# Two adaptively modulated layers with MLA/differential attention, matrix-memory mixing and gated feed-forward

A Trainium2 kernel in Tile, and a series of changes to it. Each change is traced through the code, then its result is given.

The kernel runs 640 tokens as five tiles of 128 through two layers: layer 0 mixes with latent and differential attention, layer 1 with a gated recurrent state, and each ends in `ffn7`, which forms its input products from seven block products per unit. Weights come over the SP queue by `wload`, each load chained behind the previous one through `loads`; steps 2 and 4 of a unit add a second block by `G.dma_start`. They are split by `wprep` into a high and a low part on ScalarE and VectorE and multiplied on TensorE, with `live` refilled up to `NW[0]`. Beside this, `ada_gen` makes the modulation rows `vecs`, all but rows 0 and 1 of layer 0, in 80 blocks, 32 for layer 0 and 48 for layer 1. Each block loads one weight tile and takes two `ada_dot` steps against `cB[0]` and `cB[1]`, advanced in halves from points scattered over the code. Slots of the tagged pools and the dependencies on each tile order the engines.

## The inputs

The reference program's inputs, by name, type and shape:

~~~text
x_prompt: float32 [1, 128, 1024]
x_sample: float32 [1, 512, 1024]
cache_mla_ckv: float32 [1, 1, 128, 128]
cache_mla_krope: float32 [1, 1, 128, 32]
cache_diff_k: float32 [1, 1, 4, 128, 128]
cache_diff_v: float32 [1, 1, 4, 128, 128]
state_mlstm_C: float32 [1, 1, 2, 8, 64, 128]
state_mlstm_n: float32 [1, 1, 2, 8, 64]
state_mlstm_m: float32 [1, 1, 2, 8]
c: float32 [1, 1024]
c_ctx: float32 [1024]
w_ada: float32 [2, 1024, 6144]
b_ada: float32 [2, 6144]
g_mix: float32 [2, 1024]
g_ffn: float32 [2, 1024]
w_ffn_in: float32 [2, 1024, 5632]
w_ffn_out: float32 [2, 2816, 1024]
w_in_ab: float32 [1, 1024, 1952]
g_q_lora: float32 [1, 256]
g_kv_lora: float32 [1, 128]
w_uq: float32 [1, 256, 768]
w_ukv: float32 [1, 128, 1024]
diff_lambda: float32 [1, 4, 64]
g_diff_subln: float32 [1, 128]
w_out_ab: float32 [1, 1024, 1024]
w_in_c: float32 [1, 1024, 3104]
b_gate_c: float32 [1, 32]
g_mlstm: float32 [1, 128]
w_out_c: float32 [1, 1024, 1024]
g_final: float32 [1024]
~~~

## The kernel

This version passes the check below. Parts that the changes do not touch are left out, as marked.

~~~python
import math
from contextlib import contextmanager
import numpy as np
import concourse.bass as bass
import concourse.tile as tile
from concourse import mybir
F32 = mybir.dt.float32
F32R = mybir.dt.float32r
BF16 = mybir.dt.bfloat16
AF = mybir.ActivationFunctionType
ALU = mybir.AluOpType
AX = mybir.AxisListType
PSUM = bass.MemoryType.PSUM
NT = 5
TOK = 640
EPS = 1e-6
LAM_INIT = 0.8 - 0.6 * math.exp(-0.3 * 0)
SCALE_A = 96.0 ** -0.5
SCALE_B = 64.0 ** -0.5
ACT_SET = "natural_log_exp_and_others"
ADA_IN = [0, 0, 0, 2, 2, 2, 2, 2, 1, 1, 1, 0, 0]
ADA_VO = [1, 0, 1, 1]
ADA_MLA = {1: 1, 2: 1, 3: 1, 4: 1, 5: 1, 6: 1, 9: 1, 11: 1, 13: 1, 14: 1, 16: 1, 19: 1, 21: 1, 24: 2, 26: 1, 28: 1, 29: 1, 31: 1, 33: 1, 34: 1, 36: 1, 38: 1}
PARTS = [8, 1, 3, 2, 5, 4, 7, 6]
BACK_MLA = {1: 0, 4: 2, 5: 5, 8: 1}
BACK_DIFF = {1: 0, 2: 0, 3: 1, 4: 2, 5: 3, 6: 3, 7: 4, 8: 1}
MAX_BACK = 5
KEY_STACKS = {2: [(0, 0), (0, 1), (1, 0)], 10: [(1, 1)], 11: [(2, 0)], 15: [(2, 1), (3, 0)], 17: [(3, 1)], 16: [(4, 0)], 26: [(4, 1)]}
MERGED_T = {(3, 3): [(2, 1), (4, 1)], (2, 2): [(1, 1)], (1, 3): [(0, 0), (0, 1)], (2, 0): [(1, 0)], (3, 2): [(2, 0), (3, 0), (4, 0)]}
ATT_END = [('begin', 0), ('begin', 2), ('begin', 1), ('step', 4), ('step', 1), ('begin', 3), ('step', 2), ('T', 3), ('step', 0), ('step', 3)]
HEAD_STEP = [('last', -2), ('state', -1), ('scores', 0), ('out0', -1), ('keys', 0), ('weights', 0), ('out1', -1), ('out3', -1), ('pair', 1), ('out2', -1), ('out4', -1), ('decay', 1)]
LOOP_OUT = {(7, 'scores'): [('begin', 0)], (6, 'out3'): [('T', 2)], (7, 'out1'): [('T', 3)], (8, 'out0'): [('T', 4)], (8, 'weights'): [('begin', 1)], (6, 'keys'): [('T', 0)], (6, 'out4'): [('T', 1)], (8, 'out2'): [('begin', 2)], (8, 'decay'): [('begin', 3)]}
OUT_ORDER = [4, 0, 2, 1, 3]
GROUPS7 = [(0, 6), (6, 12), (12, 18), (18, 22)]
ORDER7 = [4, 0, 1, 2, 3]
def order7(l, d0, d1):
    us = range(d0 // 2, d1 // 2)
    steps = [(u, n) for u in us for n in range(7)]
    if l == 1 and d0 == 0:
        first = [(0, 0), (0, 1), (1, 0)]
        steps = first + [s for s in steps if s not in first]
    return steps
def build(tc, nc, A):
    from contextlib import ExitStack
    with ExitStack() as ctx:
        _build(ctx, tc, nc, A)
def _build(ctx, tc, nc, A):
    V, S, G, PE, SP = nc.vector, nc.scalar, nc.gpsimd, nc.tensor, nc.sync
    pool = lambda name, bufs, **kw: ctx.enter_context(tc.tile_pool(name=name, bufs=bufs, **kw))
    cp = pool("cp", 1)
    Lp = pool("Lp", 5)
    Wp = pool("Wp", 5)
    Tp = pool("Tp", 7)
    sp = pool("sp", 11)
# ... lines 55 to 57 left out
    xs_dram = dp.tile([TOK, 1024], F32, name="xs_dram", tag="xs")
    xa_dram = [dp.tile([TOK, 1024], F32, name=f"xa_dram{l}", tag=f"xa{l}") for l in range(2)]
    m_dram = dp.tile([64, TOK], F32, name="m_dram", tag="md")
    e_dram = dp.tile([64, 512], F32, name="e_dram", tag="ed")
    cnt = [0]
    def nm(s):
        cnt[0] += 1
        return f"{s}_{cnt[0]}"
    def L(name, dt=F32):
        return Lp.tile([128, 5160], dt, name=nm(name), tag="L")
    def T(cols, name="t", dt=F32):
        return Tp.tile([128, cols], dt, name=nm(name), tag="t")
    def ts(cols, name="ts", dt=F32):
        return sp.tile([128, cols], dt, name=nm(name), tag="ts", bufs=6)
    def sm(cols=1):
        return sp.tile([128, cols], F32, name=nm("s"), tag=f"s{cols}")
    def u1(name="u1"):
        return u1p.tile([128, 512], F32, name=nm(name), tag="u1")
    def u2(name="u2"):
        return u2p.tile([128, 2, 512], F32, name=nm(name), tag="u2")
    def gate_slot(name):
        return cp.tile([128, 2, 1024], F32, name=nm(name), tag="gate")
# ... lines 80 to 82 left out
    ones = cp.tile([128, 1], F32, name="ones")
    eps = cp.tile([128, 1], F32, name="eps")
    V.memset(eps, EPS)
    V.memset(ones, 1.0)
    lnb = cp.tile([128, 1], F32, name="lnb")
    V.memset(lnb, math.log(1.0 - LAM_INIT))
    cT = cp.tile([128, 2, 8], F32, name="cT")
    SP.dma_start(cT, A["cT"])
    ident = cp.tile([128, 128], F32, name="ident")
    SP.dma_start(ident, A["ident"])
    bT = cp.tile([128, 2, 6, 8], F32, name="bT")
    gT = cp.tile([128, 2, 2, 8], F32, name="gT")
    def sigmoid(out, src):
        S.activation(out, src, AF.Exp, scale=-1.0)
        S.activation(out, out, AF.Ln, bias=ones[0:out.shape[0]])
        S.activation(out, out, AF.Exp, scale=-1.0)
    cs = cp.tile([128, 2, 8], F32, name="cs")
# ... lines 100 to 103 left out
    cB = [cp.tile([128, 1024], F32, name=f"cB{c}", tag=f"cB{c}") for c in range(2)]
    vecs = [cp.tile([128, 6, 8, 2], F32, name=f"vecs{l}") for l in range(2)]
    neglam = cp.tile([128, 1], F32, name="neglam")
    def wspecs():
        def chunk(src, nkc):
            for u in range(nkc // 2):
                yield src[:, 2 * u:2 * u + 2, :]
# ... lines 111 to 132 left out
    NW = [5]
    HELD = 5
    specs = wspecs()
    raws = []
    ready = []
    own7 = [None]
    live = [0]
    loads = []
    def load(raw, src):
        if loads:
            with tc.issue_after(loads[-1]):
                i = SP.dma_start(raw, src)
        else:
            i = SP.dma_start(raw, src)
        loads[:] = [i.ins]
    def wload():
        src = next(specs, None)
        if src is None:
            return False
        live[0] += 1
        if isinstance(src, tuple):
            st, step = src
            first, second = {0: ((0, 0), None), 1: ((0, 1), None), 2: ((1, 0), (1, 1)), 4: ((1, 0), (0, 0)), 6: ((1, 1), None)}.get(step, (None, None))
            if first:
                u = st["n"]
                if step > 1 or st["n"] + st["l"] == 0 or (st["l"], u, step) == (1, 1, 0):
                    raw = Wp.tile([128, 2, 4, 128], F32, name=nm("wr"), tag="raw", bufs=4)
                elif u == 0:
                    raw = cp.tile([128, 2, 4, 128], F32, name=nm("wr"), tag=f"cB{step}")
                else:
                    place = 2 * (u % 2) + step
                    if own7[0] is None:
                        own7[0] = L("own")
                    raw = own7[0][:, place * 1024:(place + 1) * 1024].rearrange("p (d k c) -> p d k c", d=2, c=128)
                st[step] = raw
                load(raw, st["u"][first])
                if second:
                    G.dma_start(raw, st["u"][second], accum_op=ALU.add)
            raws.append(src)
            return True
        raw = Wp.tile(list(src.shape), F32, name=nm("wr"), tag="raw", bufs=4)
        load(raw, src)
        raws.append(raw)
        return True
    def wprep(n=99):
        for _ in range(min(n, len(raws))):
            if n == 99 and live[0] - len(raws) >= HELD:
                break
            raw = raws.pop(0)
            if isinstance(raw, tuple):
                st, step = raw
                if step == 3:
                    V.tensor_tensor(out=st[0], in0=st[0], in1=st[2], op=ALU.add)
                    V.tensor_tensor(out=st[1], in0=st[1], in1=st[0], op=ALU.add)
                raw = st[{3: 0, 5: 1}.get(step, step)]
            hi = Wp.tile(list(raw.shape), F32R, name=nm("whi"), tag="hi")
            lo = Wp.tile(list(raw.shape), F32R, name=nm("wlo"), tag="lo")
            S.copy(hi, raw)
            V.tensor_tensor(out=lo, in0=raw, in1=hi.bitcast(F32), op=ALU.subtract)
            ready.append((hi, lo))
    def wfill(limit=None):
        while live[0] < (limit or NW[0]) and wload():
            wprep()
    def take():
        if not ready:
            wprep(1)
        if not ready:
            wfill(live[0] + 1)
        return ready.pop(0)
    def done(n=1, prep=True):
        live[0] -= n
        if prep:
            wprep()
            wfill()
        else:
            while live[0] < NW[0] and wload():
                pass
    def ada_fin(l, j, ms):
        dst = vecs[l][:, j, ms, :]
        ln = ms.stop - ms.start
        V.tensor_tensor(out=dst, in0=dst, in1=bT[:, l, j, ms].unsqueeze(2).to_broadcast([128, ln, 2]), op=ALU.add)
        if j in (1, 4):
            g = gT[:, 0 if j == 1 else 1, l, ms].unsqueeze(2).to_broadcast([128, ln, 2])
            V.scalar_tensor_tensor(out=dst, in0=dst, scalar=1.0, in1=g, op0=ALU.add, op1=ALU.mult)
    def ada_dot(l, j, m, w, cs_=(0, 1)):
        for c in cs_:
            junk = T(1024, "junk", BF16)
            V.scalar_tensor_tensor(out=junk, in0=w, scalar=1.0, in1=cB[c], op0=ALU.mult, op1=ALU.mult,
                                   accum_out=vecs[l][:, j, m, c:c + 1])
    g_dram = {}
    pend = []
    def ada_gen():
        for l in range(2):
            for j in ((2, 3, 4, 5) if l == 0 else (0, 1, 2, 3, 4, 5)):
                for m in range(8):
                    if own7[0] is None:
                        raw = Wp.tile([128, 1024], F32, name=nm("araw"), tag="raw", bufs=4)
                        load(raw, A["w_adaT"][l, j, m])
                    else:
                        raw = own7[0][:, 4096:5120]
                        load(raw, A["w_adaT"][l, j, m])
                    ada_dot(l, j, m, raw, (0,))
                    yield
                    ada_dot(l, j, m, raw, (1,))
                    if m == 7:
                        ada_fin(l, j, slice(0, 8))
                    if m == 1 and pend:
                        pend.pop()()
                    yield
                def gates_out(l=l, j=j):
                    ps = u1("gT")
                    PE.transpose(ps[0:16, 0:128], vecs[l][:, j].rearrange("p m c -> p (m c)"), ident)
                    rows = ts(128, "grow")
                    S.copy(rows[0:16], ps[0:16, 0:128])
                    gd = dp.tile([8, 2, 128], F32, name=nm("gd"), tag=nm("gd"))
                    G.dma_start(gd.rearrange("m c d -> (m c) d"), rows[0:16])
                    g_dram[(l, j)] = gd
                if j in (2, 5):
                    pend.append(gates_out)
        yield
        yield
        pend.pop()()
    ada = ada_gen()
    adan = [0]
    def half_ada():
        next(ada, None)
        adan[0] += 0.5
    def bg_ada(n):
        for _ in range(2 * n):
            half_ada()
    def load_gate(l, j):
        while (l, j) not in g_dram:
            bg_ada(1)
        g = gate_slot("g")
        for c in range(2):
            src = g_dram[(l, j)][:, c, :].unsqueeze(0).to_broadcast([128, 8, 128])
            G.dma_start(g[:, c, :].rearrange("p (m d) -> p m d", d=128), src)
        return g
    def mm3(ps, sh, sl, mh, ml, first, last):
        PE.matmul(ps, sh, mh, start=first, stop=False)
        PE.matmul(ps, sh, ml, start=False, stop=False)
        PE.matmul(ps, sl, mh, start=False, stop=last)
    def nat(ps, hh, hl, t, ch, part=None, hook=None):
        n = 8 if part is not None else 2 * len(ch)
        sl = slice(t * 128, (t + 1) * 128)
        for u, (wh, wl) in enumerate(ch):
            if part is not None and part != u // 2:
                continue
            for k2 in range(2):
# ... lines 282 to 285 left out
    def trans_gemm(outs, wh, wl, hh, hl, nkc=8):
        for kc in range(nkc):
            for i, (w_, h_) in enumerate(((wh, hh), (wh, hl), (wl, hh))):
                for ps, sl in outs:
                    PE.matmul(ps, w_(kc), h_[:, kc, sl], start=(kc == 0 and i == 0), stop=(kc == nkc - 1 and i == 2))
    EVEN = [(0, 320), (320, 640)]
    SKEW = [(0, 384), (384, 640)]
    def outs_of(ps2, cuts):
        return [(ps2[:, i, 0:b - a], slice(a, b)) for i, (a, b) in enumerate(cuts)]
    def start_pair(us, wfs, hh, hl, norm_last):
        norm_last()
        for c, (a, b) in enumerate(SKEW):
            for p in range(2):
                trans_gemm([(us[c][:, p, 0:b - a], slice(a, b))], wfs[2 * p], wfs[2 * p + 1], hh, hl)
    def rstd_of(ssq, n, post=None):
        r = sm(ssq.shape[-1])
        S.activation(r, ssq, AF.Ln, bias=eps, scale=1.0 / n)
        S.activation(r, r, AF.Exp, scale=-0.5, **({} if post is None else {"bias": post}))
        return r
    split_ins = []
    @contextmanager
    def after_split():
        with tc.issue_after(split_ins[0]), tc.issue_after(split_ins[1]):
            yield
    def split_hT(f3, hh, hl, ks, t):
        tok = slice(t * 128, (t + 1) * 128)
        a = S.copy(hh[:, ks, tok], f3)
        b = V.tensor_tensor(out=hl[:, ks, tok], in0=f3, in1=hh[:, ks, tok].bitcast(F32), op=ALU.subtract)
        split_ins[:] = [a.ins, b.ins]
    def ssq0(x_ap):
        junk = T(512, "junk", BF16)
        q = sp.tile([128, 1], F32, name=nm("q"), tag="q", bufs=6)
        S.activation(junk, x_ap[:, 0:512], AF.Square, scale=1.0 / 32, accum_out=q)
        V.tensor_scalar_add(q, q, EPS)
        return q
# ... lines 321 to 327 left out
    def norm_a(x_ap, q):
        r = norm_r(x_ap, q)
        xn = []
        for half in range(2):
            b = T(512, "xn")
            src = x_ap[:, half * 512:(half + 1) * 512]
            if half == 0:
                V.tensor_scalar_mul(b, src, r)
            else:
                S.activation(b, src, AF.Copy, scale=r)
            xn.append(b)
        return xn
# ... lines 340 to 355 left out
    def norm_b(xn, t, vec, which, hh, hl):
        for half, f in enumerate(norm_f(xn, t, vec, which)):
            split_hT(f.rearrange("p (m t) -> p m t", t=128), hh, hl, slice(half * 4, half * 4 + 4), t)
    def hT_pair():
        a, b = L("hh", F32R), L("hl", F32R)
        v = lambda z: z[:, 0:5120].rearrange("p (k t) -> p k t", t=640)
        return v(a), v(b)
    class Halves:
        def __init__(self, s):
            self.s, self.tiles = s, {}
        def __getitem__(self, i):
            p, k, tok = i
            if isinstance(k, slice):
                return self.tiles[k.start // 4][:, self.s, :, tok]
            return self.tiles[k // 4][:, self.s, k % 4, tok]
    def mT_tile(src, t, hh, hl, halves=(0, 1)):
        for half in halves:
            ps = u1("mt")
            for m in range(4):
                PE.transpose(ps[:, m * 128:(m + 1) * 128], src[:, (half * 4 + m) * 128:(half * 4 + m + 1) * 128], ident)
            split_hT(ps.rearrange("p (m t) -> p m t", t=128), hh, hl, slice(half * 4, half * 4 + 4), t)
    def residual(ps, t, half, gate, x_old, x_new, c0=0, c1=512):
        cols = slice(half * 512 + c0, half * 512 + c1)
        tmp = T(c1 - c0, "tmp")
        V.tensor_tensor(out=tmp, in0=ps, in1=gate[:, 0 if t < 4 else 1, cols], op=ALU.mult)
        V.tensor_tensor(out=x_new[:, t, cols], in0=tmp, in1=x_old, op=ALU.add)
    def proj_step(ch, t, half, mh, ml, gate, xdram, x, ps=None, hook=None):
        xr = T(512, "xr")
        G.dma_start(xr, xdram[t * 128:(t + 1) * 128, half * 512:(half + 1) * 512])
        begun = ps is not None
        if not begun:
            ps = u1("op")
        nat(ps, mh, ml, t, ch, 1 if begun else None, hook)
        residual(ps, t, half, gate, xr, x)
    def take_n(n):
        return [take() for _ in range(n)]
    FORMS = ["f1", "f2", "t1", "t2", "t3", "f3", "t4"]
    class Forms:
        def __init__(self):
            big = [L("form", F32R) for _ in range(2)]
            r = [b[:, 1280 * i:1280 * (i + 1)] for b in big for i in range(4)]
            for tag, n in (("stp", 3096), ("ph", 2968)):
                z = cp.tile([128, n], F32R, name=nm("form"), tag=tag)
# ... lines 399 to 401 left out
        def view(self, z):
            return z.rearrange("p (k t) -> p k t", t=320)
# ... lines 404 to 411 left out
        def tile(self, xn, t, vec, which):
            f = [z.rearrange("p (m t) -> p m t", t=128) for z in norm_f(xn, t, vec, which)]
            if t < 2:
                self.first(f, slice(t * 128, t * 128 + 128))
                self.old[t] = f[0]
            elif t < 4:
                self.second(self.old.pop(t - 2), f, slice(t * 128 - 256, t * 128 - 128))
            else:
                a, b = ([z[:, :, c:c + 64] for z in f] for c in (0, 64))
                self.first(a, slice(256, 320))
                self.second(a[0], b, slice(256, 320))
        def first(self, f, cols):
            for i in range(2):
                self.split(("f1", "f2")[i], f[i], cols, True)
# ... lines 426 to 444 left out
    def ffn7(l, forms, norm_last, bg, gate_fn, tile_done):
# ... lines 446 to 448 left out
        def product(outs, n, start, stop=True):
            wh, wl = take()
            fh, fl = forms.p[FORMS[n]]
            for e in range(2):
                for k in range(4):
                    for i, (w_, f_) in enumerate(((wh, fh), (wh, fl), (wl, fh))):
                        PE.matmul(outs[e], w_[:, e, k, :], f_[:, k, :], start=(start and k == 0 and i == 0), stop=(stop and k == 3 and i == 2),
                                  skip_group_check=True)
        def silu(d_):
# ... lines 458 to 470 left out
        def one(name):
            p = u2(name)[:, :, 0:320]
            return [p[:, e] for e in range(2)], [(slice(0, 2), p)]
        def two(name):
            p = [u1(name)[:, 0:320] for _ in range(2)]
            return p, [(slice(e, e + 1), p[e].unsqueeze(1)) for e in range(2)]
        def add(out, in0, ps):
            for e, p in ps[1]:
                V.tensor_tensor(out=v2(out)[:, e], in0=v2(in0)[:, e], in1=p, op=ALU.add)
        units = {}
        def step(u, n, i):
            w = units.setdefault(u, {})
            if n == 0:
                w["X"] = one("ffx")
                product(w["X"][0], 0, True, False)
                w["a1"] = T(640, "a1")
                S.copy(v2(w["a1"]), w["X"][1][0][1])
            elif n == 1:
                Y = two("ffy")
                product(Y[0], 1, True)
                a1 = w.pop("a1")
                if u == 0:
                    norm_last()
                add(a1, a1, Y)
                w["sA"] = silu(a1)
            elif n == 2:
                w["Z"] = (two if u == 0 else one)("ffz")
                product(w["Z"][0], 2, True, False)
            elif n == 3:
                product(w["X"][0], 3, False)
                al = w["al"] = T(640, "al")
                S.copy(v2(al), w.pop("X")[1][0][1])
                w["b2"] = T(640, "b2")
                add(w["b2"], al, w["Z"])
            elif n == 4:
                w["W"] = two("ffw")
                product(w["W"][0], 4, True, False)
                add(w["b2"], w["b2"], w["W"])
                if u == 0:
                    forms.last(*(z[:, 3840:5120] for z in g2))
            elif n == 5:
                product(w["Z"][0], 5, False)
                a2 = T(640, "a2")
                add(a2, w["al"], w.pop("Z"))
                put(silu(a2), w.pop("b2"), i, 1)
            else:
                product(w["W"][0], 6, False)
                al = w.pop("al")
                add(al, al, w.pop("W"))
                put(w.pop("sA"), al, i, 0)
            done()
        for gi, (d0, d1) in enumerate(GROUPS7):
            for u, n in order7(l, d0, d1):
                step(u, n, 2 * u - d0)
                if l == 0 and (u, n) in ((1, 2), (1, 4), (1, 6), (2, 2), (2, 4), (2, 6), (3, 2), (3, 6)):
                    bg_ada(1)
            if gate is None:
                gate = gate_fn()
            final = gi == len(GROUPS7) - 1
            if final:
                NW[0] = 5
                own7[0] = None
                x = L("x")[:, 0:5120].rearrange("p (t c) -> p t c", c=1024)
            ffn_out(l, x, gh, gl, final, (d1 - d0) // 2, gate, bg, tile_done)
    def ffn_out(l, x, gh, gl, final, n, gate, bg, tile_done):
        def resid(ps, t, half, c0=0, c1=512):
            cols = slice(half * 512 + c0, half * 512 + c1)
            at = xa_dram[l][t * 128:(t + 1) * 128, cols]
            tmp = T(c1 - c0, "tmp")
            V.tensor_tensor(out=tmp, in0=ps, in1=gate[:, 0 if t < 4 else 1, cols], op=ALU.mult)
            if final:
                V.tensor_tensor(out=x[:, t, cols], in0=tmp, in1=x[:, t, cols], op=ALU.add)
            else:
                G.dma_start(at, tmp, accum_op=ALU.add)
        if final:
            for half in range(2):
                for t in range(NT):
                    cols = slice(half * 512, (half + 1) * 512)
                    G.dma_start(x[:, t, cols], xa_dram[l][t * 128:(t + 1) * 128, cols])
        for half in range(2):
            ch = take_n(n)
            for t in range(NT):
                ps = u1("fo")
                last = final and half == 1
                if l == 1 and last and t == NT - 1:
                    for c0 in (0, 256):
                        p_ = (u1("fo") if c0 else ps)[:, 0:256]
                        nat(p_, gh, gl, t, [(wh[:, :, c0:c0 + 256], wl[:, :, c0:c0 + 256]) for wh, wl in ch])
                        resid(p_, t, half, c0, c0 + 256)
# ... lines 560 to 563 left out
                if t == NT - 1:
                    done(1, not last)
                resid(ps, t, half)
                if final:
                    tile_done(x, t, half)
                bg(t)
                if t == NT - 1:
                    done(len(ch) - 1, not last)
    big = [L("ada")[:, 0:5120].rearrange("p (u c) -> p u c", c=1024) for _ in range(2)]
    by_k = lambda i, m: big[i][:, m % 5, :].rearrange("p (k c) -> p k c", c=128)
    def ada_load(m):
        SP.dma_start(by_k(0, m), A["w_ada0"][m])
        if m < 1:
            SP.dma_start(by_k(1, m), A["w_ada1"][m])
        else:
            SP.dma_start(big[1][:, m % 5, :], A["w_adaT"][0, 1, m])
    SP.dma_start(bT, A["bT"])
    SP.dma_start(gT, A["gT"])
    xin = []
    for t in range(NT):
        if t == 0:
            ada_load(0)
        xt = Wp.tile([128, 1024], F32, name=nm("xin"), tag="hi")
        SP.dma_start(xt, A["x"][t * 128:(t + 1) * 128, :])
        xin.append(xt)
    wload()
# ... lines 590 to 596 left out
    ph = cp.tile([128, 2968], F32, name="ph0", tag="ph")
    o = 0
    def carve(n):
        nonlocal o
        r = ph[:, o:o + n]
        o += n
        return r
# ... lines 604 to 616 left out
    ckc = ts(128, "ckc")
    SP.dma_start(ckc, A["ckvTc"])
    SP.dma_start(lv, A["lam"])
    SP.dma_start(gcq, A["g_q"])
    SP.dma_start(gkv, A["g_kv"])
    SP.dma_start(cos32, A["cos32"])
    SP.dma_start(sin32, A["sin32"])
    SP.dma_start(cos64, A["cos64"])
    SP.dma_start(sin64, A["sin64"])
    SP.dma_start(krT[64:96, 512:640], A["krTc"])
    SP.dma_start(cdv, A["cdv"])
    SP.dma_start(gsub, A["g_sub"])
    xnT = L("xnT")[:, 0:5120].rearrange("p (k t) -> p k t", t=640)
    hh, hl = hT_pair()
    chK = []
    def silu_rows():
        for c in range(2):
            ps = u2("cB")
            for k in range(8):
                PE.transpose(ps[:, k // 4, (k % 4) * 128:(k % 4 + 1) * 128], cs[:, c, k:k + 1].to_broadcast([128, 128]), ident)
            V.tensor_copy(cB[c], ps.rearrange("p a b -> p (a b)"))
# ... lines 638 to 654 left out
    def to_xnT(t):
        for half in range(2):
            (V.tensor_copy if half else S.copy)(xnT[:, half * 4:half * 4 + 4, t * 128:(t + 1) * 128],
                                                xns[t][half].rearrange("p (m t) -> p m t", t=128))
    def by_pe(j, m):
        ps = pk1[:, 1, 16 * j + 2 * m:16 * j + 2 * m + 2]
        for kc in range(8):
            PE.matmul(ps, by_k(j, m)[:, kc, :], cs[:, :, kc], start=(kc == 0), stop=(kc == 7))
# ... lines 663 to 668 left out
    def dot(m, c):
        ada_dot(0, 1, m, big[1][:, m % 5, :], (c,))
# ... lines 671 to 678 left out
    def low_part(kc):
        V.tensor_tensor(out=hl[:, kc, :], in0=xnT[:, kc, :], in1=hh[:, kc, :].bitcast(F32), op=ALU.subtract)
    ssq, xns = {}, {}
    ENG = mybir.EngineType
    with tc.manual_schedule(engines={ENG.PE, ENG.Activation, ENG.DVE}):
# ... lines 684 to 707 left out
        for kc in range(8):
# ... lines 709 to 721 left out
            for n, (ps, (wh, wl), t, cols) in enumerate([(accA[t], wa, t, 416) for t in range(NT)] +
                                                        [(accK[t], wk, t, 512) for t in range(2)]):
                if kc == 0 and n == 2:
                    by_pe_done(0, 1)
                    dot(1, 0)
# ... lines 727 to 758 left out
    def kcol(t):
        return slice(t * 128, (t + 1) * 128) if t < 4 else slice(640, 768)
    late = []
    def run_late():
        while late:
            late.pop(0)()
# ... lines 765 to 831 left out
    def post_v(ps, t):
        S.copy(dv[:, t].rearrange("p h d -> p (h d)"), ps)
        if t == 4:
            G.dma_start(A["o_dv"].rearrange("h t d -> t h d"), dv[:, t])
# ... lines 836 to 845 left out
    for n, (ch, t, name, post) in enumerate(jobs):
        if ch is None:
            if t == 0:
                chc = take_n(4)
# ... lines 850 to 861 left out
        post(ps, t)
        bg_ada(ADA_IN[n])
    mg = L("mg")
    merged = mg[:, 0:5120].rearrange("p (t c) -> p t c", c=1024)
# ... lines 866 to 875 left out
    sinT = T(640, "sinT")
    SP.dma_start(cosT, A["cosT"])
    SP.dma_start(sinT, A["sinT"])
    wukv = take()
    wur = take()
# ... lines 881 to 918 left out
    def soft_max(S_ps):
        mx = sm()
        V.tensor_reduce(out=mx, in_=S_ps, axis=AX.XY if len(S_ps.shape) == 3 else AX.X, op=ALU.max, negate=True)
        return mx
    def soft_exp(S_ps, mx, out_p):
        l = sm()
        S.activation(out_p, S_ps, AF.Exp, bias=mx, accum_out=l)
        return l
    def pT(P, nb, PT=None):
        if PT is None:
            PT = T(nb * 128, "PT")
# ... lines 930 to 938 left out
    def k_stack(h, i):
        if i == 0:
            if h < 4:
                kst[h] = Wp.tile([128, 2, 512], F32R, name=nm("kst"), tag="hi" if h < 2 else "lo")
            else:
                kst[h] = Wp.tile([128, 4, 2, 128], F32R, name=nm("kst"), tag="raw", bufs=4)
# ... lines 945 to 948 left out
    def q_stack(t, p):
        q_ = qst[(t, p)] = Wp.tile([128, 2, 512], F32R, name=nm("qst"), tag="raw", bufs=4)
# ... lines 951 to 957 left out
    def mla_item(h, t):
# ... lines 959 to 962 left out
        def scores():
            P = T(640 if t < 4 else 128, "P")
# ... lines 965 to 974 left out
        def trans():
            st["rl"] = sm()
            V.reciprocal(st["rl"], st["l"])
            st["PT"] = pT(st["P"], nb)
        def values():
            ops = u1("av")
            for b in range(nb):
                PE.matmul(ops[:, 0:64], st["PT"][:, b * 128:(b + 1) * 128], vhead[h][:, kb + b, :], start=(b == 0), stop=(b == nb - 1))
            V.tensor_scalar_mul(merged[:, t, h * 64:(h + 1) * 64], ops[:, 0:64], st["rl"])
        return {1: scores, 4: trans, 5: values}
    def diff_item(h, t):
# ... lines 986 to 988 left out
        def scores(i):
            r = slice(i * 64, i * 64 + 64)
            P = T(640 if t < 4 else 128, "P")
# ... lines 992 to 1013 left out
        def trans():
            slot = pt2[h % 2] if nb == 5 and t * 4 + h >= 2 else None
            st["PT"] = pT(st["P"][0], nb, slot)
        def values():
# ... lines 1018 to 1023 left out
        def rms():
            junk = ts(128, "junk", BF16)
            if h == 0:
                rq[t] = sp.tile([128, 4], F32, name=nm("rq"), tag="q", bufs=6)
            S.activation(junk, merged[:, t, 512 + h * 128:512 + (h + 1) * 128], AF.Square, accum_out=rq[t][:, h:h + 1])
# ... lines 1029 to 1044 left out
    def pipe(items):
        for k in range(len(items) + MAX_BACK):
            for part in PARTS:
                for i in range(max(0, k - MAX_BACK), min(k + 1, len(items))):
                    back = BACK_DIFF if 2 in items[i] else BACK_MLA
                    if part in items[i] and k - i == back[part]:
                        items[i][part]()
    lp = T(128, "lp")
# ... lines 1053 to 1069 left out
    for p in range(4):
        for e in range(2):
            for t in range(NT):
                items.append(mla_item(2 * p + e, t))
                n = 5 * (2 * p + e) + t
                fs = [half_ada] * ADA_MLA.get(n, 0) + [(lambda a=a: k_stack(*a)) for a in KEY_STACKS.get(n, [])]
                if fs:
                    items[-1][8] = lambda fs=fs: [f() for f in fs]
                if e == 1 and p < 3 and t in (0, 2):
                    items.append({1: (lambda p=p: q_gen(p + 1)) if t == 0 else (lambda p=p: k_gen(p + 1))})
                    if p == 2 and t == 2:
                        items[-1][8] = lambda: done(2)
    mh = ml = gate = ch = None
    def alloc_m():
        nonlocal mh, ml, gate, ch
        mh, ml = hT_pair()
        gate = load_gate(0, 2)
    def mt_item(t, half):
        return {1: lambda: mT_tile(merged[:, t, :], t, mh, ml, (half,))}
# ... lines 1089 to 1091 left out
        for h in range(4):
            if h % 2 == 0:
                firsts.append(len(items))
            items.append(diff_item(h, t))
            if h == 0:
                items.append(diff_item(t, 4))
            if (t, h) == (1, 1):
                items[-1][8] = alloc_m
            items += [mt_item(*a) for a in MERGED_T.get((t, h), [])]
    for n, k in enumerate(firsts):
        prev = items[k - 2]
        prev[8] = lambda n=n, f=prev.get(8): (f and f(), q_stack(n // 2, n % 2))
    qs = {}
    acc0 = {}
    def weights0(n):
        nonlocal ch
        if ch is None:
            ch = []
        if len(ch) < n:
            if n == 4:
                NW[0] = 5
                wfill()
            ch += take_n(n - len(ch))
    def begin0(t):
        weights0(2)
        if t % 2 == 0:
            acc0[t], acc0[t + 1] = (lambda p: (p[:, 0, :], p[:, 1, :]))(u2("op"))
        nat(acc0[t], mh, ml, t, ch, 0)
        half_ada()
    def step0(t):
        def f():
            weights0(4)
            proj_step(ch, t, 0, mh, ml, gate, A["x"], x, acc0.get(t))
            qs[t] = ssq0(x[:, t, :])
            bg_ada(1)
            if t == order[-1]:
                done(4)
        return {1: f}
    order = [t for what, t in ATT_END if what == "step"]
    for what, t in ATT_END:
        items.append(step0(t) if what == "step" else mt_item(t, 1) if what == "T" else {1: lambda t=t: begin0(t)})
    pipe(items)
    while adan[0] < 24:
        bg_ada(1)
    def second_half7(l, gate, xdram, x):
        vec = vecs[l]
        ch = take_n(4)
        forms = prev = None
        for t in ORDER7:
            def hook(u):
                nonlocal forms
                if u == 2 and prev is not None:
                    if forms is None:
                        forms = Forms()
                    forms.tile(*prev, vec, 3)
                if t == ORDER7[-1]:
                    done()
            proj_step(ch, t, 1, mh, ml, gate, xdram, x, hook=hook)
            prev = (norm_a(x[:, t, :], qs[t]), t)
            G.dma_start(xa_dram[l][t * 128:(t + 1) * 128, :], x[:, t, :])
        return forms, (lambda: forms.tile(*prev, vec, 3))
    NW[0] = 8
    while adan[0] % 1:
        half_ada()
    forms, nl = second_half7(0, gate, A["x"], x)
    nxt = {}
    def tile_done0(x, t, half):
        if half == 0:
            qs[t] = ssq0(x[:, t, :])
            return
        G.dma_start(xs_dram[t * 128:(t + 1) * 128, :], x[:, t, :])
        if t > 0:
            if t == 1:
                nxt["h"] = hT_pair()
            norm_b(nxt["xn"], t - 1, vecs[1], 0, *nxt["h"])
        nxt["xn"] = norm_a(x[:, t, :], qs[t])
    def bg0(t):
        if t % 2 == 0 and own7[0] is not None:
            bg_ada(1)
    ffn7(0, forms, nl, bg0, lambda: load_gate(0, 5), tile_done0)
    hh, hl = nxt["h"]
    ph = cp.tile([128, 2968], F32, name="ph1", tag="ph")
    o = 0
    stp = cp.tile([128, 2, 2, 2, 3, 129], F32, name="stp", tag="stp")
    G.memset(stp.rearrange("p a e d k c -> p (a e d k c)"), 0.0)
    C0p = carve(1032).rearrange("p (a e d c) -> p a e d c", a=2, e=2, c=129)
    u_nat = carve(320).rearrange("p (t r) -> p t r", r=64)
    e_nat = carve(320).rearrange("p (t r) -> p t r", r=64)
    tri = carve(640)
    ncol = carve(16)
    dec2 = carve(16).rearrange("p (k d t) -> p k d t", k=2, t=4)
    gml = carve(128)
    wk2 = [tri[:, 0:576], ph[:, o - 128:o + 448]]
    gnb = T(192, "gnb")
    bgb = gnb[:, 160:192]
    G.dma_start(bgb, A["b_g"])
    m0r = sm()
    G.dma_start(m0r, A["m0r"])
    G.dma_start(tri, A["tri"])
    for a in range(2):
        G.dma_start(C0p[:, a], A["C0p"][a])
    G.dma_start(gml, A["g_ml"])
    og_ = L("og")
    og = og_[:, 0:5120].rearrange("p (t c) -> p t c", c=1024)
    gs = gate_slot("gscr").rearrange("p a b -> p (a b)")
    la, M, Fr = gs[:, 0:640], gs[:, 640:1280], gs[:, 1280:1920]
    wq = [take(), take()]
    pqq = [u2("qk"), u2("qk")]
    wf = lambda w, i: (lambda kc: w[i][:, kc, :])
    start_pair(pqq, [wf(wq[0], 0), wf(wq[0], 1), wf(wq[1], 0), wf(wq[1], 1)], hh, hl,
               lambda: norm_b(nxt["xn"], 4, vecs[1], 0, hh, hl))
    with after_split():
        done(2)
# ... lines 1205 to 1220 left out
    def gates_b():
        pt = g2["i"] = u2("liT")
        for t in range(NT):
            PE.transpose(flat(pt)[0:64, t * 128:(t + 1) * 128], lin[:, t, :], ident)
# ... lines 1225 to 1274 left out
    for i in range(2, 8):
# ... lines 1276 to 1281 left out
        else:
            S.activation(v2(kT[:, i - 4, :]), pp[:, :, 0:320], AF.Copy, scale=0.125)
        bg_ada(1)
    v1_ = L("v1")
    v1 = v1_.rearrange("p (t h c) -> p t h c", h=8, c=129)
# ... lines 1287 to 1291 left out
    def qp_of(pr, d):
        k = (2 * pr + d) % 4
        return qps[:, k * 512:(k + 1) * 512]
    def load_pair(pr):
# ... lines 1296 to 1302 left out
        for d in range(2):
            E = qp_of(pr, d)
            for e in range(2):
                row = d * 32 + 2 * pr + e
                SP.dma_start(E[e * 64:e * 64 + 64, :], e_dram[row:row + 1, :].to_broadcast([64, 512]))
            c = 127 if d == 0 else 0
            G.tensor_copy(decs[pr][:, d, :], E.rearrange("p (t c) -> p t c", c=128)[:, :, c])
            G.tensor_tensor(out=E, in0=E, in1=qT[:, pr, 0:512], op=ALU.mult)
    def keys_by_token(pr):
        kns[pr] = Wp.tile([128, 5, 128], F32, name=nm("kn"), tag="raw", bufs=4)
        pt = u2("kn")
        for t in range(NT):
            PE.transpose(flat(pt)[:, t * 128:(t + 1) * 128], kT[:, pr, t * 128:(t + 1) * 128], ident)
        S.copy(kns[pr].rearrange("p t c -> p (t c)"), flat(pt))
    def load_d(h):
        for d in range(2):
            row = d * 32 + h
            D = Ds[(h, d)] = T(640, "D")
            SP.dma_start(D, m_dram[row:row + 1, :].to_broadcast([128, 640]))
            D3 = D.rearrange("p (t c) -> p t c", c=128)
            for t in range(NT):
# ... lines 1324 to 1337 left out
    VO = [(32, (0, 384), None), (0, (384, 768), None), (0, (768, 1024), (0, 256)), (0, None, (256, 640)), (0, None, (640, 1024))]
    GATES = {(0, 4): gates_a, (1, 1): gates_b, (1, 2): gates_c, (3, 0): gates_d}
    for i, (o, vr, orr) in enumerate(VO):
        ch = take_n(4)
        for t in range(NT):
# ... lines 1343 to 1359 left out
            if (i, t) == (4, 1):
                emit("decay", 0)
            bg_ada(ADA_VO[i] if i < 4 else t < 2)
            if (i, t) in GATES:
                GATES[(i, t)]()
            if t == NT - 1 and i < 4:
                done(4)
    hs_ = L("hs")
# ... lines 1368 to 1374 left out
    def s_mul(h):
        st = sts.pop(h)
        for d in range(2):
            D = Ds.pop((h, d))
            PT = PTs[(h, d)] = D.rearrange("p (t c) -> p t c", c=128)
# ... lines 1380 to 1382 left out
    def s_wk(h):
        wk = wk2[h % 2].rearrange("p (t c) -> p t c", c=64)
        wks[h] = [wk[:, 0:5], wk[:, 4:9]]
        for d in range(2):
            D = Ds[(h, d)]
# ... lines 1388 to 1405 left out
    def last_state(h):
# ... lines 1407 to 1412 left out
        c3 = co[0:64].rearrange("p (d c) -> p d c", c=129)
        SP.dma_start(A["o_C"][:, h].rearrange("d k e -> k d e"), c3[:, :, 0:128])
        V.tensor_copy(ncol[0:64].rearrange("p (d h) -> p d h", h=8)[:, :, h], c3[:, :, 128])
    def o_mm(h, t):
# ... lines 1417 to 1438 left out
    def o_sq(h, t):
        if t == 0:
            hq[h] = sp.tile([128, 5], F32, name=nm("hq"), tag="q", bufs=6)
# ... lines 1442 to 1462 left out
    def begin(t):
        nonlocal ch
        if not acc:
            ch = take_n(4)
        if t % 2 == 0:
            acc[t], acc[t + 1] = (lambda p: (p[:, 0, :], p[:, 1, :]))(u2("op"))
        nat(acc[t], mh, ml, t, ch, 0)
    def half_T(t, half):
        if half not in mh.tiles:
            mh.tiles[half] = ml.tiles[half] = L("m", F32R)[:, 0:5120].rearrange("p (s k t) -> p s k t", s=2, t=640)
        mT_tile(hs[:, t, :], t, mh, ml, (half,))
# ... lines 1474 to 1497 left out
    def tile_done1(x, t, half, c0=None):
        nonlocal gfin
        if gfin is None:
            gfin = cp.tile([128, 1024], F32, name="gfin", tag="cB0")
            G.dma_start(gfin, A["g_fin"])
        if half == 0:
            qs[t] = ssq0(x[:, t, :])
        elif c0 is None:
            r = norm_r(x[:, t, :], qs[t])
            for half in range(2):
                cols = slice(half * 512, (half + 1) * 512)
                V.scalar_tensor_tensor(out=x[:, t, cols], in0=x[:, t, cols], scalar=r, in1=gfin[:, cols], op0=ALU.mult, op1=ALU.mult)
                SP.dma_start(dst(t)[:, cols], x[:, t, cols])
        elif c0 == 0:
            a = sm()
# ... lines 1513 to 1515 left out
        else:
# ... lines 1517 to 1523 left out
            S.dma_start(dst(t)[:, 0:384], x[:, t, 0:384])
            SP.dma_start(dst(t)[:, 768:1024], x[:, t, 768:1024])
            SP.dma_start(dst(t)[:, 384:768], x[:, t, 384:768])
    ffn7(1, forms, nl, lambda t: None, lambda: load_gate(1, 5), tile_done1)
def _rope_tables():
# ... lines 1529 to 1542 left out
def _swap32(w):
    return w.reshape(w.shape[:-1] + (2, 2, 8))[..., ::-1, :].reshape(w.shape)
def _layout(i):
# ... lines 1546 to 1548 left out
    def nat(w):
        return w.reshape(-1, 128, w.shape[1]).transpose(1, 0, 2)
    def bc(v):
        return np.broadcast_to(v.reshape(1, -1), (128, v.size))
# ... lines 1553 to 1559 left out
    d["w_ada1"] = wa[0, :, 1024:1152].reshape(8, 128, 1, 128).transpose(2, 1, 0, 3)
    d["w_adaT"] = wa.reshape(2, 1024, 6, 8, 128).transpose(0, 2, 3, 4, 1)
    d["ffs"] = f("w_ffn_in").reshape(2, 2, 4, 128, 2, 11, 2, 128).transpose(0, 5, 4, 1, 3, 6, 2, 7)
    d["ffo"] = f("w_ffn_out").reshape(2, 22, 128, 2, 512).transpose(0, 3, 2, 1, 4)
# ... lines 1564 to 1584 left out
    d["winqk"] = wc[:, 0:1024].reshape(8, 128, 8, 128).transpose(2, 1, 0, 3)
    order = np.r_[8:16, 24:32, 0:8, 16:24]
    d["winvo0"] = nat(np.concatenate([wc[:, 3072:3104][:, order], wc[:, 1024:1408]], 1))
    for n, (a, b) in enumerate([(1408, 1792), (1792, 2304), (2304, 2688), (2688, 3072)]):
        d[f"winvo{n + 1}"] = nat(wc[:, a:b])
    d["b_g"] = bc(f("b_gate_c")[0][order])
    d["ckvTc"] = f("cache_mla_ckv")[0, 0].T
    d["krTc"] = f("cache_mla_krope")[0, 0].T
# ... lines 1593 to 1611 left out
    d["cosT"] = np.tile(ct, (4, 1))
    d["sinT"] = np.tile(st, (4, 1))
# ... lines 1614 to 1618 left out
_OUTS = {"o_yp": (128, 1024), "o_ys": (512, 1024), "o_ckv": (128, 128), "o_kr": (128, 32), "o_dk": (4, 128, 128),
         "o_dv": (4, 128, 128), "o_C": (2, 8, 64, 128), "o_n": (2, 8, 64), "o_m": (2, 8)}
def kernel(**inputs):
# ... lines 1622 to 1625 left out
    A = {k: nc.dram_tensor(k, v.shape, mybir.dt.from_np(v.dtype), kind="ExternalInput").ap() for k, v in arrays.items()}
    for k, s in _OUTS.items():
        A[k] = nc.dram_tensor(k, s, F32, kind="ExternalOutput").ap()
# ... lines 1629 to 1635 left out
~~~

## The check

Each version is built for the chip and then run in the instruction-level simulator with its race detector on. The run must end, and the outputs must be finite and agree with the reference within bounds. A version can fail by a data race (a PSUM bank conflict among them), a semaphore race, a deadlock, NaN or inf, wrong values, a read of memory that it has not written, or a refusal by the build. The simulator fills memory that was never written with NaN and refuses most reads of bytes that still belong to an earlier tile. Tile gives a tile its slot at its first write; tiles of one tag take their slots in the order in which the code first writes them, while other ready work may be reordered; a deadlock over slots is found when the kernel is built.

## Change 1, to the kernel above

~~~diff
--- before.py
+++ after.py
@@ -225,12 +225,8 @@
         for l in range(2):
             for j in ((2, 3, 4, 5) if l == 0 else (0, 1, 2, 3, 4, 5)):
                 for m in range(8):
-                    if own7[0] is None:
-                        raw = Wp.tile([128, 1024], F32, name=nm("araw"), tag="raw", bufs=4)
-                        load(raw, A["w_adaT"][l, j, m])
-                    else:
-                        raw = own7[0][:, 4096:5120]
-                        load(raw, A["w_adaT"][l, j, m])
+                    raw = Wp.tile([128, 1024], F32, name=nm("araw"), tag="raw", bufs=4)
+                    SP.dma_start(raw, A["w_adaT"][l, j, m])
                     ada_dot(l, j, m, raw, (0,))
                     yield
                     ada_dot(l, j, m, raw, (1,))
@@ -522,7 +518,7 @@
         for gi, (d0, d1) in enumerate(GROUPS7):
             for u, n in order7(l, d0, d1):
                 step(u, n, 2 * u - d0)
-                if l == 0 and (u, n) in ((1, 2), (1, 4), (1, 6), (2, 2), (2, 4), (2, 6), (3, 2), (3, 6)):
+                if l == 0 and (u, n) in ((1, 4), (1, 6), (2, 2), (2, 4), (2, 6)):
                     bg_ada(1)
             if gate is None:
                 gate = gate_fn()
@@ -1123,7 +1119,8 @@
             weights0(4)
             proj_step(ch, t, 0, mh, ml, gate, A["x"], x, acc0.get(t))
             qs[t] = ssq0(x[:, t, :])
-            bg_ada(1)
+            if t in order[:2]:
+                half_ada()
             if t == order[-1]:
                 done(4)
         return {1: f}
~~~

The change loads every `ada_gen` block into a `Wp` tile of tag `raw` by an unchained `SP.dma_start`, drops three of the eight background points in `ffn7`, and replaces `step0`'s `bg_ada(1)` by two half steps. Two things are to be checked: whether the four `raw` slots are always freed without a circular wait, and whether each row of `vecs` is finished before its first reader.

`raw` has four slots, and in code order `ada_gen` holds one at a time: a block's second `ada_dot` stands before the next block's load. Within the tag, first writes follow the code, so an ada tile also comes behind every `raw` weight tile written before it.

Attention gives 13 (`ADA_IN`) + 11.5 (`ADA_MLA`) + 2 (`begin0`) + 1 (`step0`) = 27.5 blocks, rounded to 28; rows 3 and 4 of `vecs[0]` end at 24. Layer 0's `ffn7` adds 5, `load_gate(0, 5)` one more to reach 34, and `bg0` 18: 52, past the 48 that `norm_b` needs. The `range(2, 8)` loop adds 6 and the `VO` loop 17, making 75.

Blocks 76 to 80 are left to `load_gate(1, 5)`, called after group 0's steps in layer 1's `ffn7`. Unit 0, step 0 of that group loads into `tag=f"cB{step}"`, one slot, held by `cB[0]` until those blocks' `ada_dot`. Their `raw` tiles come behind unit 0's step 2 tile, whose `load` is chained behind the step 0 load. That load waits for `cB0`, and the circle closes.

Verdict: it deadlocks.

Result: the version deadlocked.

~~~text
DeadlockException: Deadlock detected!
Tile wr_2141_11172 (needed by I-11173, InstDMACopy from kernel.py::144) is waiting for a slot of tag 'cB0' of pool 'cp' (bufs=1); all of that tag's slots are held by cB0_101.
If the tiles on a line above must be live at the same time, raise bufs= for their tag or give some of them another tag.
  line 1626, in kernel: with tile.TileContext(nc) as tc:
~~~

## Change 2, to the kernel above

~~~diff
--- before.py
+++ after.py
@@ -227,10 +227,10 @@
                 for m in range(8):
                     if own7[0] is None:
                         raw = Wp.tile([128, 1024], F32, name=nm("araw"), tag="raw", bufs=4)
-                        load(raw, A["w_adaT"][l, j, m])
+                        SP.dma_start(raw, A["w_adaT"][l, j, m])
                     else:
                         raw = own7[0][:, 4096:5120]
-                        load(raw, A["w_adaT"][l, j, m])
+                        SP.dma_start(raw, A["w_adaT"][l, j, m])
                     ada_dot(l, j, m, raw, (0,))
                     yield
                     ada_dot(l, j, m, raw, (1,))
~~~

The change issues both `ada_gen` loads by plain `SP.dma_start` instead of `load`, so they neither follow nor extend the order kept in `loads`. Two things are to be checked: whether the order of weight and ada loads on the SP queue leaves no circular wait over the `raw` slots, and whether each write of `own7[0][:, 4096:5120]` stays behind the last `ada_dot` reading it.

`load` chains each call behind `loads[-1]` and then replaces it. With ada loads outside, weight loads stay chained to each other, an order the old chain already implied; one kind of edge goes and none is added. First writes of tag `raw` follow the code, and an ada tile there is released by its own two `ada_dot` calls, which wait for no later weight.

Those calls also read `cB[0]`, whose single slot layer 1's unit 0 takes. Blocks done by `(4, 1)` of the `VO` loop are 32 + 8 + 18 + 6 + 17 = 81, above 80. At that point `NW[0]` is 5 with four `VO` chunks live, and `begin` still has four chunks to take before unit 0, so every reader of `cB[0]` precedes that load.

Weights in `own7` use places 0 to 3, columns below 4096. A block's `ada_dot(l, j, m, raw, (1,))` precedes the next load in code, and the overlap of bytes makes that load wait for it. This is a tracked dependency, independent of `loads`, so the columns are rewritten only after both reads.

Verdict: it passes the check.

Result: the version passed the check.

## Change 3, to the kernel above

~~~diff
--- before.py
+++ after.py
@@ -1166,8 +1166,9 @@
             norm_b(nxt["xn"], t - 1, vecs[1], 0, *nxt["h"])
         nxt["xn"] = norm_a(x[:, t, :], qs[t])
     def bg0(t):
-        if t % 2 == 0 and own7[0] is not None:
-            bg_ada(1)
+        half_ada()
+        if t == 1:
+            half_ada()
     ffn7(0, forms, nl, bg0, lambda: load_gate(0, 5), tile_done0)
     hh, hl = nxt["h"]
     ph = cp.tile([128, 2968], F32, name="ph1", tag="ph")
~~~

The change makes `bg0` advance `ada_gen` by half a block at every token tile, with one extra half at `t == 1`, whether or not `own7[0]` is set. Two things are to be checked: whether `raw` tiles taken in the last group, when `own7[0]` is `None`, can get slots without a circular wait, and whether `vecs[1]` rows 0 and 1 are complete before `tile_done0` calls `norm_b`.

Each pass of `ffn_out` over five token tiles now runs six halves: three whole blocks, opened and closed inside the pass. A block's second `ada_dot` precedes the next load, so in code order ada holds one `raw` slot at a time. `NW[0]` was 8 and `HELD` is 5, so `wprep` leaves at most three entries in `raws`: 3 + 1 fits four slots.

In the last group `NW[0]` is 5. From 8 live, half 0's two `done` calls at its last tile lead to 7 and 6, so no weight is loaded and `raws` shrinks to one; half 1's `done` calls also come only at its last tile. Each ada load follows weight loads that already have slots and finds a slot free.

Rows 0 and 1 of `vecs[1]` are blocks 33 to 48. Attention ends at 32, the steps add 8 and three earlier groups 18, so 58 are done before `tile_done0` is first called. The total by the `VO` loop's `(4, 1)` is 32 + 8 + 24 + 6 + 17 = 87, so all 80 blocks have read `cB[0]` before layer 1's unit 0 takes its slot.

Verdict: it passes the check.

Result: the version passed the check.

## Change 4, to the kernel above

~~~diff
--- before.py
+++ after.py
@@ -225,12 +225,8 @@
         for l in range(2):
             for j in ((2, 3, 4, 5) if l == 0 else (0, 1, 2, 3, 4, 5)):
                 for m in range(8):
-                    if own7[0] is None:
-                        raw = Wp.tile([128, 1024], F32, name=nm("araw"), tag="raw", bufs=4)
-                        load(raw, A["w_adaT"][l, j, m])
-                    else:
-                        raw = own7[0][:, 4096:5120]
-                        load(raw, A["w_adaT"][l, j, m])
+                    raw = Wp.tile([128, 1024], F32, name=nm("araw"), tag="raw", bufs=4)
+                    load(raw, A["w_adaT"][l, j, m])
                     ada_dot(l, j, m, raw, (0,))
                     yield
                     ada_dot(l, j, m, raw, (1,))
@@ -522,7 +518,7 @@
         for gi, (d0, d1) in enumerate(GROUPS7):
             for u, n in order7(l, d0, d1):
                 step(u, n, 2 * u - d0)
-                if l == 0 and (u, n) in ((1, 2), (1, 4), (1, 6), (2, 2), (2, 4), (2, 6), (3, 2), (3, 6)):
+                if l == 0 and (u, n) in ((1, 4), (1, 6), (2, 2), (2, 4), (2, 6)):
                     bg_ada(1)
             if gate is None:
                 gate = gate_fn()
~~~

The change makes `ada_gen` always load into a `Wp` tile of tag `raw` through `load`, never into `own7[0][:, 4096:5120]`, and drops three of the eight background points in `ffn7`. Two things are to be checked: whether ada and weight tiles can share the four `raw` slots in the chained load order without a circular wait, and whether `vecs[1]` is ready when `tile_done0` calls `norm_b`.

An ada tile of tag `raw` is released by its two `ada_dot` calls, and the second stands before the next block's load, so in code order ada holds one slot. In layer 0's `ffn7`, `NW[0]` is 8 and `HELD` is 5, so at most three entries wait in `raws`; a waiting step 3 brings no tile and keeps `st[2]` instead. Unit 0, whose steps 0 and 1 also use `raw`, is split before the first ada point, so three and one fit four slots there.

Attention ends at 32 blocks, the steps add 5 and `bg0` adds 18: 55, beyond block 48, where rows 0 and 1 of `vecs[1]` end. `norm_b` finds them ready.

The remaining points add 6 and 17, giving 78 of 80. Blocks 79 and 80 are therefore run by `load_gate(1, 5)`, after group 0's steps in layer 1's `ffn7`. Unit 0, step 0 of that group needs a tile of tag `cB0`, whose one slot `cB[0]` keeps until the `ada_dot` calls of 79 and 80. Their loads go through `load`, chained behind the step 0 load, which waits for `cB0`. Neither can issue: a deadlock.

Verdict: it deadlocks.

Result: the version deadlocked.

~~~text
DeadlockException: Deadlock detected!
Tile wr_2150_11190 (needed by I-11191, InstDMACopy from kernel.py::144) is waiting for a slot of tag 'cB0' of pool 'cp' (bufs=1); all of that tag's slots are held by cB0_101.
If the tiles on a line above must be live at the same time, raise bufs= for their tag or give some of them another tag.
  line 1625, in kernel: with tile.TileContext(nc) as tc:
~~~

## Change 5, to the kernel above

~~~diff
--- before.py
+++ after.py
@@ -522,7 +522,7 @@
         for gi, (d0, d1) in enumerate(GROUPS7):
             for u, n in order7(l, d0, d1):
                 step(u, n, 2 * u - d0)
-                if l == 0 and (u, n) in ((1, 2), (1, 4), (1, 6), (2, 2), (2, 4), (2, 6), (3, 2), (3, 6)):
+                if l == 0 and (u, n) in ((1, 4), (1, 6), (2, 2), (2, 4), (2, 6)):
                     bg_ada(1)
             if gate is None:
                 gate = gate_fn()
~~~

The change removes the background `bg_ada(1)` calls after steps (1, 2), (3, 2) and (3, 6) of `ffn7` for layer 0. Two things are to be checked: whether any ada blocks that `load_gate(0, 5)` then generates in one run can get their buffers without a circular wait, and whether `ada_gen` still finishes every `vecs[1]` row before `norm_b` and later readers use it.

`g_dram[(0, 5)]` is set when `pend` is popped at `m == 1` of the first layer 1 row, in block 34. Attention ends at 13 + 11.5 + 2 + 5 = 31.5 blocks, rounded to 32, and the five remaining points make 37. `load_gate(0, 5)` thus generates no block at all, and no ada buffer is asked for there.

`bg0` adds 6 in each of three groups: 55, past block 48, so `norm_b` has rows 0 and 1 of `vecs[1]`. The `range(2, 8)` loop adds 6 and the `VO` loop adds 17, giving 78. The last two blocks of row 5 remain for `load_gate(1, 5)`, which stands after group 0's steps in layer 1's `ffn7`.

That group's first `take()` needs unit 0, step 0, which `wload` puts in `tag=f"cB{step}"` of `cp`, with one slot. `cB[0]` holds it until the `ada_dot` calls of blocks 79 and 80. Both branches of `ada_gen` use `load`, so those blocks' loads are chained behind the step 0 load. It waits for `cB0`, `cB0` waits for the dots, and the dots wait for loads behind it.

Verdict: it deadlocks.

Result: the version deadlocked.

~~~text
DeadlockException: Deadlock detected!
Tile wr_2127_11167 (needed by I-11168, InstDMACopy from kernel.py::144) is waiting for a slot of tag 'cB0' of pool 'cp' (bufs=1); all of that tag's slots are held by cB0_101.
If the tiles on a line above must be live at the same time, raise bufs= for their tag or give some of them another tag.
  line 1629, in kernel: with tile.TileContext(nc) as tc:
~~~
